# A change to a kernel

A Trainium2 kernel in raw Bass. Each change is traced through the code before it is run; then its result is given, and at the end why.

## The inputs

From the reference program:

~~~python
D_MODEL = 1024
BATCH = 1
SEQ = 512
DEPTH = 2
N_EVEN = (DEPTH + 1) // 2
N_ODD = DEPTH // 2
MIX_WIDTH = D_MODEL
HALF = MIX_WIDTH // 2
ML_HEADS = 4
ML_HD = HALF // ML_HEADS
ML_CHUNK = 64
FOX_HEADS = 8
FOX_HD = HALF // FOX_HEADS
FOX_QBLOCK = 128
SSM_HEADDIM = 64
SSM_HEADS = HALF // SSM_HEADDIM
SSM_GROUPS = 2
SSM_HPG = SSM_HEADS // SSM_GROUPS
SSM_STATE = 128
SSM_CONV = 4
SSM_CHUNK = 128
SSM_CONV_CH = HALF + 2 * SSM_GROUPS * SSM_STATE
POOL_WINDOWS = (2, 4, 8, 16)
POOL_GROUPS = 4
POOL_GW = HALF // POOL_GROUPS
D_FF = 256 * ((8 * D_MODEL // 3 + 255) // 256)
FFN_CONV = 3
EVEN_IN = 4 * HALF + 2 * ML_HEADS + 3 * HALF + FOX_HEADS
ODD_IN = HALF + SSM_CONV_CH + SSM_HEADS + HALF
LN_EPS = 1e-5
ALPHA = (2.0 * DEPTH) ** 0.25
BETA = (8.0 * DEPTH) ** -0.25
DEPTH_2 = 1
GDN_HEADS = 8
GDN_DK = 128
GDN_DV = 128
GDN_CONV = 4
GDN_CHUNK = 64
DSA_HEADS = 8
DSA_KV_HEADS = 2
DSA_DH = 128
IDX_HEADS = 8
IDX_DIM = 64
TOPK_MAX = 256
Q_BLOCK = 128
D_FF_2 = 2816
def setup_inputs(seed=0):
    out = dict(first_inputs(seed))
    for name, value in second_inputs(seed + 1).items():
        if name != "x":
            out[name + "_2"] = value
    return out
def setup_inputs(seed=0):
    import zlib
    import numpy as np
    out = dict(_drawn_inputs(seed))
    spreads = {}
    factors = {'ev_ml_norm': 8.0,
     'od_conv_b': 5.307,
     'od_d_skip': 7.016,
     'od_ssm_norm': 6.774,
     'od_pool_b': 6.859,
     'ffn_conv_b': 4.346,
     'norm1_g_2': 3.493,
     'gdn_norm_g_2': 7.94,
     'idx_k_norm_g_2': 6.529,
     'branch_gate_b_2': 8.0,
     'norm2_g_2': 11.831,
     'ffn_conv_b_2': 11.519,
     'final_g_2': 8.267}
    for name, (base, spread) in spreads.items():
        noise = np.random.default_rng([zlib.crc32(name.encode()), seed]).standard_normal(out[name].shape)
        drawn = base * np.exp(spread * noise) if base else spread * noise
        out[name] = __import__('jax').numpy.asarray(drawn.astype(out[name].dtype))
    for name, factor in factors.items():
        out[name] = (out[name] * factor).astype(out[name].dtype)
    return out
~~~

## The kernel

This version passes the check below. Parts that the changes do not touch are left out, as marked.

~~~python
from contextlib import ExitStack
import numpy as np
import concourse.bass as bass
from concourse import mybir
ALU = mybir.AluOpType
ACT = mybir.ActivationFunctionType
F32 = mybir.dt.float32
BF16 = mybir.dt.bfloat16
F32R = mybir.dt.float32r
AX_X = mybir.AxisListType.X
P = 128
SEQ = 512
# ... lines 13 to 67 left out
    def next(self, *key):
        self.n += 1
        if key:
            self.marks[key] = self.n
        return 1
    def mark(self, *key):
        self.marks[key] = self.n
    def find(self, *key):
        return self.marks.get(key, 1)
def build_program(nc, stream, params, brow, poolw, consts, xt, xn, gains, out, marks):
    with ExitStack() as ctx:
# ... lines 79 to 264 left out
        ssm_steps = [dict(h=h, j=j, sel=spread_rows(1, h), rows=parts(1, j)[0:72, j * P:], bias=small[:, 32 + j * 8 + h:33 + j * 8 + h], k=xbc[:, 4 + h // 4, j * P:(j + 1) * P],
                          q=xbc[:, 6 + h // 4, j * P:], v=xv[:, j, 64 * h:64 * h + 64], num=h // 2 % 2, first=j == 0, side=slice(64 * (h % 2), 64 * (h % 2) + 64),
                          kept=arena[:, (50 if h < 4 else 12) + j, 0:SEQ - j * P], fresh=h % 4 == 0, at=(h // 4, j),
                          last=j == TILES - 1, out=h // 2)
# ... lines 269 to 286 left out
        fox_steps = [dict(w=(i + 1) * P, q=fq[64 * e:64 * e + 64, c, i * P:(i + 1) * P], k=fk[64 * e:64 * e + 64, c, 0:(i + 1) * P],
                          more=[(spread_rows(0, 2 * c + e), parts(0, 1)[0:72, 0:(i + 1) * P], 0, (i + 1) * P), (idb[:], mqb[:], i * P, (i + 1) * P)],
                          v=[fv[:, j, 128 * c + 64 * e:128 * c + 64 * e + 64] for j in range(i + 1)], ob=1, oc=i * P, side=slice(64 * e, 64 * e + 64),
                          claim=i == fox_tiles(c)[0], last=i == fox_tiles(c)[-1] and e == 1, o=c, dst=4 + c)
                     for c in range(4) for i in fox_tiles(c) for e in (0, 1)]
        dsa_steps = [dict(w=(i + 1) * P, q=dq[:, h, i * P:(i + 1) * P], k=dk[:, h // 4, 0:(i + 1) * P],
                          more=[(idb[:], madd[:, i, 0:(i + 1) * P] if i else mqb[:], 0, (i + 1) * P)],
                          v=[dv[:, j, (h // 4) * P:(h // 4 + 1) * P] for j in range(i + 1)], ob=h % 2, oc=i * P, start=True, stop=True,
                          claim=i == 0, last=i == TILES - 1, o=h, dst=h)
# ... lines 296 to 300 left out
        for n, st in enumerate(fox_steps):
            st["ps"], st["ts"], st["lb"] = arena[:, 24 + n % 8, :], arena[:, (44, 45, 46, 47, 52, 53)[n % 6], :], (2, 3, 4, 0)[n % 4]
        for n, st in enumerate(dsa_steps):
            st["ps"], st["ts"], st["lb"] = arena[:, 48 + n % 4, :], arena[:, 52 + n % 3, :], 2 + n % 3
        @block.tensor
        def _(pe):
# ... lines 307 to 313 left out
            def products(out, wcols, xs3, first, last):
# ... lines 315 to 317 left out
                return nc.tensor.matmul(out, al, bh, start=False, stop=last)
# ... lines 319 to 473 left out
            def ssd():
                z_piece(0, 0)
                z_piece(0, 1)
                for n in range(SSM_SLOTS):
# ... lines 478 to 498 left out
                    if n % 2 and n >= 5:
                        pair = [(n - 5, ssm_steps[n - 5]), (n - 4, ssm_steps[n - 4])]
                        st = pair[0][1]
# ... lines 502 to 504 left out
                        for k, st in pair:
                            pe.wait_ge(vector_out, vector_at.find("ssd", "p", k))
                        for k, st in pair:
                            m = nc.tensor.matmul(bank[st["num"]][st["side"], st["j"] * P:], st["v"], ssm_p(k), start=st["first"], stop=st["last"])
                        m.then_inc(tensor_out, tensor_at.next("ssd", "pv", n - 4))
                        tensor_at.mark("ssd", "pv", n - 5)
                        if st["last"]:
# ... lines 512 to 522 left out
                    unit_split(u)
                w = slice(k * P, (k + 1) * P)
                m = products(bank[b][:], (whi[:, u % SLOTS, w], wlo[:, u % SLOTS, w]), (xhi[:, k, :], xlo[:, k, :]), k == 0, k == DC - 1)
                if k == DC - 1:
                    m.then_inc(units_done, 1)
                    reader[b] = (VECTOR, ("read", "z1", j))
            def add_squares(c):
                if c == 0:
                    claim(4)
                pe.wait_ge(scalar_out, scalar_at.find("ssmn", "sq", c))
                m = nc.tensor.matmul(bank[4][:], inv128[:], ssm_square[:, c, :], start=c == 0, stop=c == 3)
                if c == 3:
                    m.then_inc(tensor_out, tensor_at.next("ssmn", "ms"))
                    reader[4] = (SCALAR, ("ssmn", "log"))
            def head_sums(k):
                if k == 0:
                    claim(4)
                pe.wait_ge(scalar_out, scalar_at.find("l2", "sq", k + 1))
                for e in range(2):
                    m = nc.tensor.matmul(bank[4][32 * e:32 * e + 8, :], pick(k + e), arena[:, 48 + (k + e + 2) % 3, :], start=k == 0, stop=k == 6)
                m.then_inc(tensor_out, tensor_at.next("l2", "sum", k + 1))
                tensor_at.mark("l2", "sum", k)
                reader[4] = (VECTOR, ("l2", "sums", 0))
            def head_spread(name, k):
                claim(5 + k % 3)
                pe.wait_ge(vector_out, vector_at.find(name, "factors", k // 8))
                m = nc.tensor.matmul(bank[5 + k % 3][:], spread_rows(2, k), parts(2, 2)[0:72, :], start=True, stop=True)
                m.then_inc(tensor_out, tensor_at.next(name, "spread", k))
                reader[5 + k % 3] = (VECTOR, (name, "out", k))
            def attention(name, steps, between=None):
                N = len(steps)
                for n in range(N + 3):
                    if n < N:
                        st, b = steps[n], steps[n]["lb"]
                        claim(b)
                        W = st["w"]
                        if n == 1:
                            pe.wait_ge(vector_out, vector_at.find("masks"))
                        nc.tensor.matmul(bank[b][:, 0:W], st["q"], st["k"], start=True, stop=False)
                        for x, (l, r, c0, c1) in enumerate(st["more"]):
                            m = nc.tensor.matmul(bank[b][:, c0:c1], l, r, start=False, stop=x == len(st["more"]) - 1)
                        m.then_inc(tensor_out, tensor_at.next(name, "logits", n))
                        reader[b] = (SCALAR, (name, "exp", n))
                    if 2 <= n < N + 2:
                        k, st = n - 2, steps[n - 2]
                        b = 5 + k % 2
                        claim(b)
                        pe.wait_ge(vector_out, vector_at.find(name, "p", k))
                        for j in range(st["w"] // P):
                            m = nc.tensor.transpose(bank[b][:, j * P:(j + 1) * P], st["ps"][:, j * P:(j + 1) * P], ident)
                        m.then_inc(tensor_out, tensor_at.next(name, "t", k))
                        reader[b] = (SCALAR, (name, "pt", k))
                    if n >= 3:
                        k, st = n - 3, steps[n - 3]
                        b = st["ob"]
                        if st["claim"]:
                            claim(b)
                        pe.wait_ge(scalar_out, scalar_at.find(name, "pt", k))
                        J = st["w"] // P
                        for j in range(J):
                            m = nc.tensor.matmul(bank[b][:, st["oc"]:st["oc"] + P], st["v"][j], st["ts"][:, j * P:(j + 1) * P],
                                                 start=st["start"] and j == 0, stop=st["stop"] and j == J - 1)
                        m.then_inc(tensor_out, tensor_at.next(name, "pv", k))
                        if st["last"]:
                            reader[b] = (VECTOR if name == "dsa" else SCALAR, (name, "o", st["o"]))
                    if between is not None:
                        between(n)
            def pair_logits(n):
                if n % 8 == 0:
                    pe.wait_ge(vector_out, vector_at.find("read", "fq", n // 8))
                    pe.wait_ge(scalar_out, scalar_at.find("read", "fk", n // 8))
                pair = [(x, fox_steps[x]) for x in (n, n + 1)]
                for x, st in pair:
                    claim(st["lb"])
                for x, st in pair:
                    nc.tensor.matmul(bank[st["lb"]][:, 0:st["w"]], st["q"], st["k"], start=True, stop=False)
                for x, st in pair:
                    for y, (l, r, c0, c1) in enumerate(st["more"]):
                        m = nc.tensor.matmul(bank[st["lb"]][:, c0:c1], l, r, start=False, stop=y == len(st["more"]) - 1)
                    m.then_inc(tensor_out, tensor_at.next("fox", "logits", x))
# ... lines 603 to 622 stand in the diff
                            pe.wait_ge(scalar_out, scalar_at.find("fox", "pt", k))
                        J = pair[0][1]["w"] // P
# ... lines 625 to 635 stand in the diff
                        h, j = ml_order[n]
                        c0, b = j * P, 2 if n % 2 == 0 else 6
                        if n == 0:
                            pe.wait_ge(vector_out, vector_at.find("parts", 0))
                        if j == 0:
                            pe.wait_ge(vector_out, vector_at.find("read", "mq", h))
                            pe.wait_ge(scalar_out, scalar_at.find("read", "mk", h))
                        claim(b)
                        nc.tensor.matmul(bank[b][:, 0:SEQ - c0], spread_rows(0, h), parts(0, 0)[0:72, c0:], start=True, stop=False)
                        m = nc.tensor.matmul(bank[b][:, 0:P], idb[:], mtb[:], start=False, stop=True)
                        m.then_inc(tensor_out, tensor_at.next("ml", "e", n))
                        reader[b] = (SCALAR, ("ml", "w", n))
                        claim(3)
                        m = nc.tensor.matmul(bank[3][:, 0:SEQ - c0], mk[:, h, c0:c0 + P], mq[:, h, c0:], start=True, stop=True)
                        m.then_inc(tensor_out, tensor_at.next("ml", "s", n))
                        reader[3] = (VECTOR, ("ml", "p", n))
                    for (name, i), k in ml_pieces[2 * n]:
                        piece(name, i, k)
                    if n >= 2:
                        k = n - 2
                        h, j = ml_order[k]
                        if j == 0:
                            claim(h % 2)
                        if h == 0:
                            pe.wait_ge(vector_out, vector_at.find("centred", j))
                        pe.wait_ge(vector_out, vector_at.find("ml", "p", k))
                        m = nc.tensor.matmul(bank[h % 2][:, j * P:], mv[:, j, h * P:(h + 1) * P], ml_p(k), start=j == 0, stop=j == TILES - 1)
                        m.then_inc(tensor_out, tensor_at.next("ml", "pv", k))
                        reader[h % 2] = (VECTOR, ("hn", "out", h))
                    head_norms(n)
                    for (name, i), k in ml_pieces[2 * n + 1]:
                        piece(name, i, k)
            def head_norms(n):
                h, x = divmod(n - 4, 4)
                if x == 0 and 0 <= h < ML_HEADS:
                    claim(7)
                    m = nc.tensor.matmul(bank[7][:], spread_rows(0, h), parts(0, 2)[0:72, :], start=True, stop=True)
                    m.then_inc(tensor_out, tensor_at.next("ml", "floor", h))
                    reader[7] = (SCALAR, ("ml", "floor", h))
                h, x = divmod(n - 6, 4)
                if x == 0 and 0 <= h < ML_HEADS:
                    claim(7)
                    pe.wait_ge(vector_out, vector_at.find("ml", "summed", h))
                    nc.tensor.matmul(bank[7][:], ones[:, 0:P], ml_sums(h), start=True, stop=True).then_inc(tensor_out, tensor_at.next("ml", "den", h))
                    reader[7] = (VECTOR, ("ml", "den", h))
                h, x = divmod(n - 7, 4)
                if x == 0 and 0 <= h < ML_HEADS:
                    claim(7)
                    pe.wait_ge(scalar_out, scalar_at.find("hn", "sq", h))
                    nc.tensor.matmul(bank[7][:], inv128[:], square[h % 2], start=True, stop=True).then_inc(tensor_out, tensor_at.next("hn", "ms", h))
                    reader[7] = (VECTOR, ("hn", "var", h))
            out0_part = token_parts("out0", lambda k: k, lambda k, tt: pe.wait_ge(vector_out, vector_at.find("xl", "mix0", k)))
            def beside_fox(n):
                head_norms(ML_SLOTS + n)
                for (name, j), k in mo_pieces.get(n, ()):
                    piece(name, j, k)
                if 32 <= n < 37:
                    for half in (0, 1):
                        out0_part(n - 32, 1, half)
            def ffn(l, norm, nxt):
                up, down = f"up{l}", f"down{l}"
                opening(norm, [(up, j, VECTOR, ("conv", l, j)) for j in (0, 1, 2)])
                for j in range(3, 2 * FC):
                    b, u = j % 4, FIRST[up] + j
                    claim(b)
                    unit_split(u)
                    for k in range(DC):
                        w = slice(k * P, (k + 1) * P)
                        m = products(bank[b][:], (whi[:, u % SLOTS, w], wlo[:, u % SLOTS, w]), (xhi[:, k, :], xlo[:, k, :]), k == 0, k == DC - 1)
                        if j == 2 * FC - 1 and k < DC - 1:
                            m.then_inc(tensor_out, tensor_at.next("operand_free", l, k))
                    m.then_inc(units_done, 1)
                    reader[b] = (VECTOR, ("conv", l, j))
                token_products(down, token_parts(down, lambda k: k % DC, lambda k, tt: pe.wait_ge(vector_out, vector_at.find("hl", l, k))), nxt)
            def columns(name, parts, n):
                claim(4)
                pe.wait_ge(vector_out, vector_at.find(name, "rows"))
                pe.wait_ge(scalar_out, scalar_at.find(name, "rows"))
                for c0, src, *rows in parts:
                    w = rows[0] if rows else n
# ... lines 716 to 975 left out
        def _(act):
# ... lines 977 to 1040 left out
                layer_root(0)
                mean_square(0)
                layer_root(1)
                turned(0, 0)
                mean_square(1)
                turned(0, 1)
                layer_root(2)
                turned(1, 0)
                turned(1, 1)
                layer_root(3)
                mean_square(2)
                split_units(end + 2)
                mean_square(3)
                turned(2, 0)
                turned(2, 1)
                turned(3, 0)
                turned(3, 1)
            def token_norm(name, nxt, eps, gain, bias=None):
                split_units(FIRST[name] + COUNT[name] + 1)
                source = 14 if bias is None else 13
                def root(tt):
                    act.wait_ge(vector_out, vector_at.find("variance", nxt, tt))
                    A(stats(tt, 15, 16), stats(tt, source, source + 1), ACT.Sqrt, bias=epsilon(eps)).then_inc(scalar_out, scalar_at.next("root", nxt, tt))
                def turned(tt, g):
                    act.wait_ge(tensor_out, tensor_at.find("turned", nxt, tt, g))
                    for c in range(4 * g, 4 * g + 4):
                        A(U[:, c, tt * P:(tt + 1) * P], bank[2 * tt + g][:, (c % 4) * P:(c % 4 + 1) * P], ACT.Identity, scale=col(gain, c),
                          bias=0.0 if bias is None else col(bias, c)).then_inc(scalar_out, scalar_at.next("x32", nxt, tt, g))
                    act.wait_ge(scalar_out, scalar_at.n)
                    A(xhi[:, 4 * g:4 * g + 4, tt * P:(tt + 1) * P], U[:, 4 * g:4 * g + 4, tt * P:(tt + 1) * P], ACT.Copy).then_inc(scalar_out, scalar_at.next("xh", nxt, tt, g))
                root(0)
                if gain is not None:
                    turned(0, 0)
                root(1)
                if gain is not None:
                    turned(0, 1)
                    turned(1, 0)
                root(2)
                if gain is not None:
                    turned(1, 1)
                root(3)
                if gain is not None:
                    turned(2, 0)
                    split_units(FIRST[name] + COUNT[name] + 2)
                    turned(2, 1)
                    turned(3, 0)
                    turned(3, 1)
            def attention(name, steps, between=None, ahead=None):
                N = len(steps)
                for n in range(N + 3):
                    if ahead is not None:
                        ahead(n)
                    if n < N:
                        st, W = steps[n], steps[n]["w"]
                        act.wait_ge(vector_out, vector_at.find(name, "max", n))
                        if n >= 4:
                            act.wait_ge(tensor_out, tensor_at.find(name, "t", n - 4))
                        A(st["ps"][:, 0:W], bank[st["lb"]][:, 0:W], ACT.Exp, bias=small[:, 200 + n % 4:201 + n % 4],
                                     accum_out=small[:, 204 + n % 4:205 + n % 4]).then_inc(scalar_out, scalar_at.next(name, "exp", n))
                    if 2 <= n < N + 2:
                        k, st = n - 2, steps[n - 2]
                        act.wait_ge(tensor_out, tensor_at.find(name, "t", k))
                        if k >= 3:
                            act.wait_ge(tensor_out, tensor_at.find(name, "pv", k - 3))
                        A(st["ts"][:, 0:st["w"]], bank[5 + k % 2][:, 0:st["w"]], ACT.Copy).then_inc(scalar_out, scalar_at.next(name, "pt", k))
                    if between is not None:
                        between(n)
            def paired_attention(between):
                N = len(fox_steps)
                for n in range(N + 9):
                    if n < N:
                        st, W = fox_steps[n], fox_steps[n]["w"]
                        act.wait_ge(vector_out, vector_at.find("fox", "max", n))
                        if n >= 8:
                            act.wait_ge(tensor_out, tensor_at.find("fox", "t", n - 8))
                        A(st["ps"][:, 0:W], bank[st["lb"]][:, 0:W], ACT.Exp, bias=small[:, 200 + n % 4:201 + n % 4],
                                     accum_out=small[:, 204 + n % 4:205 + n % 4]).then_inc(scalar_out, scalar_at.next("fox", "exp", n))
                    if 4 <= n < N + 4:
                        k, st = n - 4, fox_steps[n - 4]
                        act.wait_ge(tensor_out, tensor_at.find("fox", "t", k))
                        if k >= 6:
                            act.wait_ge(tensor_out, tensor_at.find("fox", "pv", k - 6))
                        A(st["ts"][:, 0:st["w"]], bank[5 + k % 2][:, 0:st["w"]], ACT.Copy).then_inc(scalar_out, scalar_at.next("fox", "pt", k))
                    if n >= 9 and fox_steps[n - 9]["last"]:
                        st = fox_steps[n - 9]
                        act.wait_ge(tensor_out, tensor_at.find("fox", "pv", n - 9))
                        A(MIX[:, st["dst"], :], bank[st["ob"]][:], ACT.Copy).then_inc(scalar_out, scalar_at.next("fox", "o", st["o"]))
                    between(n)
            def mlstm():
                for n in range(ML_SLOTS):
                    if n < ML_STEPS:
                        h, j = ml_order[n]
                        if n == 0:
                            act.wait_ge(vector_out, vector_at.find("gate0", "cols"))
                        act.wait_ge(tensor_out, tensor_at.find("ml", "e", n))
                        if n >= 3:
                            act.wait_ge(vector_out, vector_at.find("ml", "p", n - 3))
                        A(ml_weights(n), bank[2 if n % 2 == 0 else 6][:, 0:SEQ - j * P], ACT.Exp, bias=small[:, j * 4 + h:j * 4 + h + 1]).then_inc(scalar_out, scalar_at.next("ml", "w", n))
                    head_norms(n)
                    key_unit(n)
            def key_unit(n):
                name, j = ml_evacuate.get(n, (None, 0))
                if name == "fq":
                    split_units(FIRST["fq"] + j + AHEAD)
                if name == "fk":
                    if n < ML_SLOTS:
                        split_units(FIRST["fk"] + j + AHEAD)
                    act.wait_ge(units_done, FIRST["fk"] + j + 1)
                    A(fk[:, j, :], bank_of("fk", j)[:], ACT.Identity, bias=col("b_fk", j)).then_inc(scalar_out, scalar_at.next("read", "fk", j))
            def head_norms(n):
                h, x = divmod(n - 4, 4)
                if x == 0 and 0 <= h < ML_HEADS:
                    act.wait_ge(tensor_out, tensor_at.find("ml", "floor", h))
                    if h >= 2:
                        act.wait_ge(vector_out, vector_at.find("hn", "var", h - 2))
                    A(floor[h % 2], bank[7][:], ACT.Exp).then_inc(scalar_out, scalar_at.next("ml", "floor", h))
                h, x = divmod(n - 5, 4)
                if x == 0 and 0 <= h < ML_HEADS:
                    act.wait_ge(tensor_out, tensor_at.find("ml", "pv", 4 * h + 3))
                    if h >= 2:
                        act.wait_ge(tensor_out, tensor_at.find("hn", "ms", h - 2))
                    A(square[h % 2], bank[h % 2][:], ACT.Square).then_inc(scalar_out, scalar_at.next("hn", "sq", h))
                h, x = divmod(n - 8, 4)
                if x == 0 and 0 <= h < ML_HEADS:
                    act.wait_ge(vector_out, vector_at.find("hn", "var", h))
                    A(scale[h % 2], scale[h % 2], ACT.Ln).then_inc(scalar_out, scalar_at.next())
                    act.wait_ge(scalar_out, scalar_at.n)
                    A(scale[h % 2], scale[h % 2], ACT.Exp, scale=-0.5).then_inc(scalar_out, scalar_at.next("hn", "root", h))
            def beside_fox(n):
                head_norms(ML_SLOTS + n)
                key_unit(ML_SLOTS + n)
                if n in mo_evacuate:
                    j = mo_evacuate[n]
                    act.wait_ge(units_done, FIRST["mo"] + j + 1)
                    A(gate[:, j, :], bank[7][:], ACT.Exp, bias=small[:, 32 + j:33 + j], scale=-1.0).then_inc(scalar_out, scalar_at.next("read", "mo", j))
                if n - 1 in mo_evacuate:
                    j = mo_evacuate[n - 1]
                    act.wait_ge(vector_out, vector_at.find("mo", "one", j))
                    A(gate[:, j, :], gate[:, j, :], ACT.Ln).then_inc(scalar_out, scalar_at.next())
                    act.wait_ge(scalar_out, scalar_at.n)
                    A(gate[:, j, :], gate[:, j, :], ACT.Exp, scale=-1.0).then_inc(scalar_out, scalar_at.next("mo", "gate", j))
                if n in fox_splits:
                    split_units(fox_splits[n])
                for k in operand_at.get(n, ()):
                    mixed_high(k)
            def mixed_high(k):
                if k == 0:
                    act.wait_ge(units_done, FIRST["mo"] + COUNT["mo"])
                act.wait_ge(*((vector_out, vector_at.find("gated0", k)) if k < 4 else (scalar_out, scalar_at.find("fox", "o", k - 4))))
                A(xhi[:, k, :], MIX[:, k, :], ACT.Copy).then_inc(scalar_out, scalar_at.next("xh", "mix0", k))
            def ssd():
                for n in range(SSM_SLOTS):
                    if n < len(ssm_steps):
                        st, W = ssm_steps[n], SEQ - ssm_steps[n]["j"] * P
                        if n == 0:
                            act.wait_ge(vector_out, vector_at.find("gate1", "cols"))
                            act.wait_ge(vector_out, vector_at.find("pooled", 3))
                        act.wait_ge(tensor_out, tensor_at.find("ssd", "e", n))
                        if n >= 3:
                            act.wait_ge(vector_out, vector_at.find("ssd", "p", n - 3))
                        A(ssm_weights(n), bank[2 + n % 2][:, 0:W], ACT.Exp, bias=st["bias"]).then_inc(scalar_out, scalar_at.next("ssd", "w", n))
                        if st["fresh"]:
                            act.wait_ge(tensor_out, tensor_at.find("ssd", "s", n))
                            A(st["kept"], bank[4 + n // 2 % 2][:, 0:W], ACT.Copy).then_inc(scalar_out, scalar_at.next("ssd", "kept", st["at"]))
                    if n in z_evacuate:
                        j = z_evacuate[n]
                        unit_done("z1", j)
                        A(gate[:, j, :], bank_of("z1", j)[:], ACT.Exp, scale=-1.0).then_inc(scalar_out, scalar_at.next("z1", "exp", j))
                    if n - 1 in z_evacuate:
# ... lines 1210 to 1589 left out
        def _(dve):
# ... lines 1591 to 1721 left out
            def attention(name, steps, between=None):
                N = len(steps)
                for n in range(N + 4):
                    if name == "dsa" and n >= 4 and steps[n - 4]["last"]:
                        st = steps[n - 4]
                        dve.wait_ge(tensor_out, tensor_at.find(name, "pv", n - 4))
                        V.tensor_tensor(MIX[:, st["dst"], :], MIX[:, st["dst"], :], bank[st["ob"]][:], ALU.mult).then_inc(vector_out, vector_at.next(name, "o", st["o"]))
                    if n < N:
# ... lines 1730 to 1733 left out
                    if 1 <= n <= N:
# ... lines 1735 to 1740 left out
                    if between is not None:
                        between(n)
            def mlstm():
                for n in range(ML_SLOTS):
                    if n < ML_STEPS:
# ... lines 1746 to 1750 left out
                        if n >= 3:
                            dve.wait_ge(tensor_out, tensor_at.find("ml", "pv", n - 3))
                            dve.wait_ge(vector_out, vector_at.n)
                        V.tensor_tensor(ml_p(n), ml_weights(n), bank[3][:, 0:SEQ - j * P], ALU.mult).then_inc(vector_out, vector_at.next("ml", "p", n))
                    if n >= 2 and ml_order[n - 2][1]:
                        h, j = ml_order[n - 2]
                        total = ml_sums(h)[:, j * P:]
                        dve.wait_ge(tensor_out, tensor_at.find("ml", "pv", 4 * h))
# ... lines 1759 to 1807 left out
            def ssd():
                for n in range(SSM_SLOTS):
                    if n < len(ssm_steps):
# ... lines 1811 to 1813 left out
                        if n >= 8:
                            dve.wait_ge(tensor_out, tensor_at.find("ssd", "pv", n - 8))
# ... lines 1816 to 1825 left out
                    if n in pair_done:
                        c = pair_done[n]
                        dve.wait_ge(tensor_out, tensor_at.find("ssd", "pv", 8 * c + 7))
# ... lines 1829 to 1956 left out
            attention("fox", fox_steps, beside_fox)
# ... lines 1958 to 1963 left out
            if True:
# ... lines 1965 to 1996 left out
                def scaled_values(c):
                    dve.wait_ge(tensor_out, tensor_at.find("xt", c))
                    steps = small[:, 0:32].rearrange("p (t h) -> p t h", h=SSM_HEADS)
                    pair = steps[:, :, 2 * c:2 * c + 2].rearrange("p t (e a) -> p t e a", a=1).to_broadcast([P, TILES, 2, 64])
                    V.tensor_tensor(xv[:, :, 128 * c:128 * c + 128].rearrange("p t (e d) -> p t e d", e=2), bank[4 + c % 2][:].rearrange("p (t e d) -> p t e d", t=TILES, e=2), pair, ALU.mult).then_inc(vector_out, vector_at.next("xp", c))
# ... lines 2002 to 2375 left out
~~~

## The check

Each version is built for the chip and then run in the instruction-level simulator with its race detector on. The run must end, and the outputs must be finite and agree with the reference within bounds. A version can fail by a data race, a semaphore race, a deadlock, NaN or inf, wrong values, a read of memory that it has not written, or a refusal by the build. The simulator fills memory that was never written with NaN and refuses most reads of bytes that still belong to an earlier tile. The race detector takes semaphore waits and drains, with what follows from them, as order. Queue order serves between TensorE's matmuls and transposes, except in the row-tile case below; on another engine it does not order a compute instruction's write after an earlier compute instruction's read, whatever the distance. It also counts as data races, when nothing orders them, two engines on one PSUM bank and 32-partition quadrant, reads included; two matmuls from different row tiles of one tiling mode into one bank and quadrant; and two Pool instructions in which different Q7 cores both read or both write the same 16 partitions, the cores being counted from each operand's start partition. A wait on an engine's compute instruction covers its earlier compute instructions. Most reads of SBUF or PSUM bytes last written under another tensor's name are refused, padding included.

## Change 1, to the kernel above

~~~diff
--- before.py
+++ after.py
@@ -603,20 +603,19 @@
                     reader[st["lb"]] = (SCALAR, ("fox", "exp", x))
             def paired_attention(between):
                 N = len(fox_steps)
-                for n in range(N + 8):
-                    if 4 <= n < N + 4:
-                        k, st = n - 4, fox_steps[n - 4]
-                        b = 5 + k % 2
+                for n in range(0, N + 8, 2):
+                    for k in (n - 4, n - 3):
+                        if not 0 <= k < N:
+                            continue
+                        st, b = fox_steps[k], 5 + k % 2
                         claim(b)
                         pe.wait_ge(vector_out, vector_at.find("fox", "p", k))
                         for j in range(st["w"] // P):
                             m = nc.tensor.transpose(bank[b][:, j * P:(j + 1) * P], st["ps"][:, j * P:(j + 1) * P], ident)
                         m.then_inc(tensor_out, tensor_at.next("fox", "t", k))
                         reader[b] = (SCALAR, ("fox", "pt", k))
-                    for x in ((0, 2) if n == 0 else (n,) if n % 2 == 0 and 4 <= n < N else ()):
-                        pair_logits(x)
-                    if n % 2 and n >= 9:
-                        pair = [(n - 9, fox_steps[n - 9]), (n - 8, fox_steps[n - 8])]
+                    if n >= 8:
+                        pair = [(n - 8, fox_steps[n - 8]), (n - 7, fox_steps[n - 7])]
                         if pair[0][1]["claim"]:
                             claim(pair[0][1]["ob"])
                         for k, st in pair:
@@ -625,11 +624,14 @@
                         for j in range(J):
                             for k, st in pair:
                                 m = nc.tensor.matmul(bank[st["ob"]][st["side"], st["oc"]:st["oc"] + P], st["v"][j], st["ts"][:, j * P:(j + 1) * P], start=j == 0, stop=j == J - 1)
-                        m.then_inc(tensor_out, tensor_at.next("fox", "pv", n - 8))
-                        tensor_at.mark("fox", "pv", n - 9)
+                        m.then_inc(tensor_out, tensor_at.next("fox", "pv", n - 7))
+                        tensor_at.mark("fox", "pv", n - 8)
                         if pair[1][1]["last"]:
                             reader[pair[1][1]["ob"]] = (SCALAR, ("fox", "o", pair[1][1]["o"]))
+                    for x in ((0, 2) if n == 0 else (n,) if 4 <= n < N else ()):
+                        pair_logits(x)
                     between(n)
+                    between(n + 1)
             def mlstm():
                 for n in range(ML_SLOTS):
                     if n < ML_STEPS:
~~~

### Trace

1. Hunks, in order.
 - Loop head: `range(N + 8)` becomes `range(0, N + 8, 2)`. Transposes k = n-4 and n-3 are issued together into banks 5 and 6, reading the `ps` slots.
 - Logits call: removed from its place between the transposes and the value products. It touches banks (2, 3, 4, 0)[x % 4].
 - Value products: the condition `n % 2 and n >= 9` becomes `n >= 8`, and the pair n-9, n-8 becomes n-8, n-7. It touches bank 1 and the `ts` slots.
 - Marks: the indices of `("fox", "pv", ...)` shift to match the new pair.
 - Logits call: added again after the value products, followed by `between(n)` and `between(n + 1)`.

2. Coverage of steps. There are four values of c, two of e, and the tiles of `fox_tiles(c)`. With SEQ = 512 and P = 128 there are four tiles, so N is 32 if each c takes all of them; the definition of `fox_tiles` is left out.
 - Transposes: n = 4 gives k = 0, 1, and n = 34 gives k = 30, 31. At n = 2 both k are negative, and at n = 36 both are at least 32, so both are skipped.
 - Value products: n = 8 gives 0, 1, and the last trip, n = 38, gives 30, 31.
 - Logits: n = 0 gives 0..3, n = 4 gives 4, 5, and n = 30 gives 30, 31.
 - `between` receives 0..39, as before.
 Nothing is skipped or repeated. The two pv marks again name one increment for both members of a pair, so the count also agrees.

3. Do the joint transposes ask for something too early? At n = 8 the second one is k = 5.
 - It waits for `vector_at.find("fox", "p", 5)`. The vector lines that make p are left out. The guard `if 1 <= n <= N` suggests p(5) in vector trip 6, after the maximum of step 6. Logits 6 and 7 were issued at n = 6.
 - Its claim of bank 6 meets `reader[b] = (SCALAR, ("fox", "pt", k))` with k = 3. ScalarE makes pt(3) in its trip 7, after exp(7), and logits 7 were issued at n = 6.
 In general the pair needs scalar work up to trip n-1, and that needs logits no later than n-1. This closes with no slack left.

4. Do the slot rings still turn? At scalar trip 8, exp(8) waits for t(0), which is issued at n = 4. pt(6), in scalar trip 10, waits for pv(0), which is now issued at n = 8. The value products of 0 and 1 wait for pt(0) and pt(1), from scalar trips 4 and 5. The `ps` ring of 8 and the `ts` ring of 6 keep their waits, so no overwrite is exposed here.

5. Does the value product's claim of bank 1 keep its order against the moved logits? All fox steps have `ob=1`. Within one c the bank is claimed once: `claim=i == fox_tiles(c)[0]` holds at the group's first pair. The group's end sets `reader[pair[1][1]["ob"]] = (SCALAR, ("fox", "o", pair[1][1]["o"]))`.
 - First group: n = 8 claims bank 1 from its earlier user, and pairs 0..7 finish at n = 14 (pair 6, 7). `reader[1]` is then the scalar mark ("fox", "o", 0).
 - Second group: pair 8, 9 comes at n = 16, where `claim(pair[0][1]["ob"])` must wait for that copy out of bank 1. The body of `claim` is left out, but the `reader` table that every claim site fills is the record of who must finish first.

6. Where does ScalarE issue ("fox", "o", 0)? The line is `if n >= 9 and fox_steps[n - 9]["last"]:`. Step 7 is last, so this is scalar trip 16. In that trip the order of the code is:
 - `act.wait_ge(vector_out, vector_at.find("fox", "max", n))` with n = 16, then exp(16), because 16 < N;
 - pt(12);
 - `A(MIX[:, st["dst"], :], bank[st["ob"]][:], ACT.Copy)`, which increments for o(0).
 The Trainium skill's page on PSUM states that ScalarE's queue is strict FIFO, so the copy cannot pass the wait for max(16).

7. Who can satisfy max(16)? VectorE takes the maximum of the logits of step 16, which TensorE writes into bank 2 with `tensor_at.next("fox", "logits", x)`. The vector lines with that wait are left out, but the value cannot exist before the logits do, and a passing version must order the two. In the changed code, `pair_logits(16)` stands after the value products of n = 16 in TensorE's program.

8. The cycle, with the new trip n = 16 on TensorE:
 - t(12) and t(13) are issued;
 - `claim(1)` waits for scalar o(0);
 - scalar o(0) stands behind exp(16), which waits for vector max(16);
 - max(16) waits for logits(16);
 - logits(16) stand behind `claim(1)` on TensorE.
 No engine can go on. In the old code the same pair 8, 9 was handled at n = 17, and `pair_logits(16)` had already been issued at n = 16, so scalar trip 16 could reach its copy.

9. Does this depend on the unseen `fox_tiles`? If a group ends at step L, o is in scalar trip L+9, behind exp(L+9). The next group's first pair begins at L+1 and is issued at n = L+9, ahead of logits L+9. The cycle therefore forms at the first group boundary with L+9 < N, whatever the order of tiles within a group. With four tiles this is L = 7. No mark shift helps, because `find("fox", "o", 0)` names the same scalar instruction.

10. The remaining place is the two `between` calls after the logits. `between(n)` used to run before the transpose n-3, and now runs after it. By step 3 that transpose depends on scalar and vector trips up to n-1. Their side work pairs with TensorE's `between` of earlier trips, already issued. The tables of pieces are left out, and the printed lines show no earlier cycle here. `reader` updates for bank 7 keep their order among themselves.

11. Weighing: the transposes, the rings and the marks hold. The value products moved one trip earlier while the logits moved behind them, which closes a circular wait at n = 16 that no timing avoids. No data race or wrong operand precedes it in the printed lines. The forecast is a hang: TensorE stops at the second claim of bank 1, ScalarE before exp(16), and VectorE before the maximum of step 16.

Verdict before the run: it deadlocks (chance of passing: 3 in 100).

### Result

The version deadlocked.

~~~text
DeadlockException: Deadlock detected!
simulate(): machine quiescent with 5 timeline(s) still parked — deadlock:
  Core 0: PE waits for ACT, ACT waits for DVE, DVE waits for PE.
  Core 0: PE is stuck at I-1780 (EventSemaphore, just before kernel.py:626): scalar_out (Sem116) is 83 and must be >= 86. ACT I-12797 (Activation, kernel.py:1118) would add 1, but comes 1 instruction after I-12796, where ACT is stuck; 1041 more instructions would add to it.
  Core 0: ACT is stuck at I-12796 (EventSemaphore, just before kernel.py:1118): vector_out (Sem117) is 164 and must be >= 165. DVE I-16345 (TensorReduce, kernel.py:1735) would add 1, but comes 1 instruction after I-16344, where DVE is stuck; 1419 more instructions would add to it.
  Core 0: DVE is stuck at I-16344 (EventSemaphore, just before kernel.py:1735): tensor_out (Sem115) is 95 and must be >= 97. PE I-1782 (Matmult, kernel.py:626) would add 1, but comes 2 instructions after I-1780, where PE is stuck; 479 more instructions would add to it.
  Core 0: PL is stuck at I-15667 (EventSemaphore, just before kernel.py:1519): gains_loaded (Sem111) is 0 and must be >= 16. SP I-127 (DMACopy, kernel.py:161) would add 16, but comes 2 instructions after I-123, where SP is stuck; 4 more instructions would add to it.
  Core 0: SP is stuck at I-123 (DMACopy, kernel.py:163): units_done (Sem112) is 27 and must be >= 28. PE I-1866 (Matmult, kernel.py:318) would add 1, but comes 75 instructions after I-1780, where PE is stuck; 305 more instructions would add to it.
~~~

## Trying a fix

Step 8 found it. PE's missing scalar counts 84 to 86 fit exp(16), pt(12) and o(0); ACT's 165 is max(16); DVE's 97 is logits(16), behind the value products' 96. The logits must precede the bank 1 claim.

~~~diff
--- before.py
+++ after.py
@@ -615,4 +615,6 @@
                         m.then_inc(tensor_out, tensor_at.next("fox", "t", k))
                         reader[b] = (SCALAR, ("fox", "pt", k))
+                    for x in ((0, 2) if n == 0 else (n,) if 4 <= n < N else ()):
+                        pair_logits(x)
                     if n >= 8:
                         pair = [(n - 8, fox_steps[n - 8]), (n - 7, fox_steps[n - 7])]
@@ -629,6 +631,4 @@
                         if pair[1][1]["last"]:
                             reader[pair[1][1]["ob"]] = (SCALAR, ("fox", "o", pair[1][1]["o"]))
-                    for x in ((0, 2) if n == 0 else (n,) if 4 <= n < N else ()):
-                        pair_logits(x)
                     between(n)
                     between(n + 1)
~~~

With logits(16) issued before claim(1), max(16), exp(16), pt(12) and o(0) can finish. The later group boundaries behave alike. The logits claim banks last read by exp(n-4) and exp(n-3), which need no value product of trip n. The joint transposes still need only trips up to n-1. The remaining risk is a left-out table of side work that ties between(n) to an earlier wait, which the first deadlock could have hidden; it looks small. Chance of passing: 90 in 100.

The patched version passed the check.

The run confirms that the patch cures the fault: the wait cycle is gone and the joint transposes stay, though it was not run on a chip. It takes back one part of the change, the logits behind the value products. "The logits must precede the bank 1 claim" is too strong: ScalarE's copy for o could instead stand ahead of its trip's Exp. The step numbers 16 and 12 assume four tiles in the first group, from the left-out `fox_tiles`. That 165 is max(16) and 97 is logits(16) also rests on left-out vector lines; the TensorReduce that the message names fits.

## Why change 1 failed

The rule is in the code: waits placed in each engine's program order must not form a cycle. Before the change, the logits were issued one trip ahead of the pair's claim of bank 1, so the Exp ahead of the copy out of that bank could always finish. A chip would hang too; the Trainium skill's debugging page lists unsatisfiable semaphore waits as a cause of hangs.

The trace in hindsight. Steps 5 to 8 decided it and hold. The count that TensorE lacks fits step 5's inference about the left-out body of `claim`. Steps 2 and 9 assumed four tiles per group for n = 16; the message does not print the trip, so that number is likely, though step 9's argument for any boundary holds without it. Step 3's place for p and step 10's side work rested on left-out lines. The first run stopped at the forecast wait; the patched version, which keeps the joint transposes ahead of both `between` calls, ran to the end and shows no further cycle there.

To carry over. When work is moved behind a claim of a bank, trace the claimed bank's last reader on its own engine, and check that no wait ahead of that reader needs, directly or through another engine, the work now issued later.
